# A change to a kernel

A Trainium2 kernel in raw Bass. Each change is traced through the code before it is run; then its result is given, and at the end why.

## The inputs

From the reference program:

~~~python
D_MODEL = 1024
BATCH = 1
SEQ = 256
DEPTH = 1
HEAD_DIM = 64
N_DIFF_HEADS = D_MODEL // HEAD_DIM // 2
DIFF_QK_DIM = HEAD_DIM // 2
N_DIL_HEADS = D_MODEL // HEAD_DIM // 2
N_HEADS_TOTAL = N_DIFF_HEADS + N_DIL_HEADS
MIX_WIDTH = N_HEADS_TOTAL * HEAD_DIM
DIL_PATTERNS = ((128, 1), (512, 4), (2048, 16))
Q_BLOCK = 128
N_EXPERTS = 32
TOP_K = 4
D_FF = D_MODEL
SWIGLU_LIMIT = 7.0
SWIGLU_ALPHA = 1.702
MOE_BLOCK = 256
NORM_EPS = 1e-5
DIFF_Q_COLS = N_DIFF_HEADS * 2 * DIFF_QK_DIM
DIFF_K_COLS = N_DIFF_HEADS * 2 * DIFF_QK_DIM
DIFF_V_COLS = N_DIFF_HEADS * HEAD_DIM
DIL_Q_COLS = N_DIL_HEADS * HEAD_DIM
DIL_K_COLS = N_DIL_HEADS * HEAD_DIM
DIL_V_COLS = N_DIL_HEADS * HEAD_DIM
IN_COLS = DIFF_Q_COLS + DIFF_K_COLS + DIFF_V_COLS + DIL_Q_COLS + DIL_K_COLS + DIL_V_COLS
kernel_name = "hybrid_diffattn_dilated_moe_block"
_drawn_inputs = setup_inputs
def setup_inputs(seed: int = 0) -> dict:
    key = jax.random.key(seed)
    ks = jax.random.split(key, 18)
    f32 = jnp.float32
    nrm = lambda k, shape, scale: jax.random.normal(k, shape, f32) * scale
    return {
        "x": nrm(ks[0], (BATCH, SEQ, D_MODEL), 1.0),
        "attn_norm_w": 1.0 + nrm(ks[1], (DEPTH, D_MODEL), 0.02),
        "w_in": nrm(ks[2], (DEPTH, D_MODEL, IN_COLS), D_MODEL ** -0.5),
        "diff_lambda_q1": nrm(ks[3], (DEPTH, DIFF_QK_DIM), 0.1),
        "diff_lambda_k1": nrm(ks[4], (DEPTH, DIFF_QK_DIM), 0.1),
        "diff_lambda_q2": nrm(ks[5], (DEPTH, DIFF_QK_DIM), 0.1),
        "diff_lambda_k2": nrm(ks[6], (DEPTH, DIFF_QK_DIM), 0.1),
        "diff_subln_w": 1.0 + nrm(ks[7], (DEPTH, HEAD_DIM), 0.02),
        "w_out": nrm(ks[8], (DEPTH, MIX_WIDTH, D_MODEL), MIX_WIDTH ** -0.5),
        "ffn_norm_w": 1.0 + nrm(ks[9], (DEPTH, D_MODEL), 0.02),
        "router_w": nrm(ks[10], (DEPTH, D_MODEL, N_EXPERTS), D_MODEL ** -0.5),
        "router_b": nrm(ks[11], (DEPTH, N_EXPERTS), 0.01),
        "w_gate_up": nrm(ks[12], (DEPTH, N_EXPERTS, D_MODEL, 2 * D_FF), D_MODEL ** -0.5),
        "b_gate_up": nrm(ks[13], (DEPTH, N_EXPERTS, 2 * D_FF), 0.01),
        "w_down": nrm(ks[14], (DEPTH, N_EXPERTS, D_FF, D_MODEL), D_FF ** -0.5),
        "b_down": nrm(ks[15], (DEPTH, N_EXPERTS, D_MODEL), 0.01),
        "final_norm_w": 1.0 + nrm(ks[16], (D_MODEL,), 0.02),
    }
def setup_inputs(seed=0):
    import zlib
    import numpy as np
    out = dict(_drawn_inputs(seed))
    spreads = {}
    factors = {'b_gate_up': 8.0, 'b_down': 8.0, 'final_norm_w': 2.858}
    for name, (base, spread) in spreads.items():
        noise = np.random.default_rng([zlib.crc32(name.encode()), seed]).standard_normal(out[name].shape)
        drawn = base * np.exp(spread * noise) if base else spread * noise
        out[name] = __import__('jax').numpy.asarray(drawn.astype(out[name].dtype))
    for name, factor in factors.items():
        out[name] = (out[name] * factor).astype(out[name].dtype)
    return out
~~~

## The kernel

This version passes the check below. Parts that the changes do not touch are left out, as marked.

~~~python
import numpy as np
import concourse.bass as bass
from concourse import mybir
from concourse.alu_op_type import AluOpType as ALU
from contextlib import ExitStack
F32 = mybir.dt.float32
I32 = mybir.dt.int32
U32 = mybir.dt.uint32
BF16 = mybir.dt.bfloat16
ACT = mybir.ActivationFunctionType
AX = mybir.AxisListType
P = 128
T, D = 256, 1024
TT = T // P
KT = D // P
HD = 64
NH = 8
DK = HD // 2
EPS = 1e-5
LAM_INIT = 0.8 - 0.6
NE, TOPK, FF = 32, 4, 1024
LIMIT, ALPHA = 7.0, 1.702
CAP = 64
PAIRS = NE // 2
ROUNDS = T // CAP
SLOPES = [2.0 ** (-8.0 * (i + 1) / (2 * NH)) for i in range(2 * NH)]
FAR = 1e30
WS = 2048
GUN, DNN = 8, 2
FIRST = 3
SCRATCH = 256
EXTRA = 3
def moe_block(nc, x, attn_norm_w, w_in, lq1, lk1, lq2, lk2, subln_w, w_out, ffn_norm_w, router_w, router_b,
              w_gate_up, b_gate_up, w_down, b_down, final_norm_w, out):
    ctx = ExitStack()
    with ctx:
        def sb(name, shape, dt=F32):
            return ctx.enter_context(nc.sbuf_tensor(name, shape, dt))
        def sem(name):
            return ctx.enter_context(nc.semaphore(name))
        gu_ring = sb("gu_ring", [P, 2 * GUN, WS])
        dn_ring = sb("dn_ring", [P, 2 * DNN, WS])
        xres = sb("xres", [P, TT, D])
        mixed = sb("mixed", [P, 2 * WS + 2048 + 7424])
        hmix = mixed[:, 2 * WS:2 * WS + 2048].rearrange("p (a d) -> p a d", a=TT)
        shared = mixed[:, 2 * WS + 2048:2 * WS + 2048 + 7424]
        dn_odd = mixed[:, 0:4 * WS].rearrange("p (s c) -> p s c", s=4)
        dn_whole = [dn_ring[:, :, :], dn_odd]
        dn_slot = [dn_ring[:, 0:2, :], dn_ring[:, 2:4, :], dn_odd[:, 0:2, :], dn_odd[:, 2:4, :]]
        posm = sb("posm", [P, TT, 2 + NE * ROUNDS + 2])
        gates = sb("gates", [P, TT, NE + 1])
        ident = sb("ident", [P, P])
        iota = sb("iota", [P, CAP])
        prm = sb("prm", [P, 17])
        rb = sb("rb", [P, NE])
        ffn_p = sb("ffn_p", [P, KT])
        ffn_8 = prm[:, 0:KT]
        st = sb("st", [P, 64])
        more_rounds = sb("more_rounds", [P, 1], I32)
        hT = gu_ring[:, 12, :].rearrange("p (k t) -> p k t", k=KT)
        qkT = gu_ring[:, 13:15, :].rearrange("p s (m t) -> p (s m) t", t=T)
        vS = gu_ring[:, 15, :].rearrange("p (a c) -> p a c", a=TT)
        NB = 2 * FF + D
        dn_flat = dn_ring[:, :, :].rearrange("p s c -> p (s c)")
        bias_rows, bias_rest = dn_flat[:, 0:NB], dn_flat[:, 2 * WS:2 * WS + NB]
        def part(a, n):
            return shared[:, a:a + n]
        mixT = part(0, 2048).rearrange("p (k t) -> p k t", k=KT)
        x1T = [part(3584, 1024).rearrange("p (k t) -> p k t", k=KT)] * TT
        scores = [part(2048 + 768 * i, 768).rearrange("p (m j) -> p m j", m=2) for i in range(2)]
        probs = [part(3584 + 384 * i, 384) for i in range(2)]
        probsT = [part(4352, 384), part(2048 + 768 + 384, 384)]
        dist_diff = part(4736, 384)
        dist_dil = part(5120, 384)
        mult = part(5504, 384)
        bias3 = part(5888, NB // 2).bitcast(BF16)
        rw = part(4736, 256).rearrange("p (k e) -> p k e", k=KT)
        diag = part(1536, 256).rearrange("p (a t) -> p a t", a=TT)
        rs_row = part(1792, 256)
        ones_f = part(1280, P)
        tri = part(5120, P // 2).bitcast(BF16)
        ones = part(5120 + P // 2, P // 2).bitcast(BF16)
        lam_rows = part(2048, 4 * DK).rearrange("p (v d) -> p v d", v=4)
        prm_rows = part(3584, P)[0:16, :]
        dist_int = part(4352, 384).bitcast(I32)
        mod_int = part(3584 + P, 384).bitcast(I32)
        sel_k = part(2048, 128).bitcast(BF16).rearrange("p (a k e) -> p a k e", a=TT, k=TOPK)
        selg_k = part(2304, 256).rearrange("p (a k e) -> p a k e", a=TT, k=TOPK)
        chosen = part(2560, TT * NE).rearrange("p (a e) -> p a e", a=TT)
        logits = part(2624, TT * NE).rearrange("p (a e) -> p a e", a=TT)
        slot0 = part(2688, TT * NE).rearrange("p (a e) -> p a e", a=TT)
        logitsT = part(3072, T)
        iota_1 = part(2848, CAP)
        iota_e = part(2752, NE)
        top_v = part(2784, 16).rearrange("p (a k) -> p a k", a=TT)
        top_i = part(2800, 16).bitcast(U32).rearrange("p (a k) -> p a k", a=TT)
        top_f = part(2816, 16).rearrange("p (a k) -> p a k", a=TT)
        top_e = part(2832, 16).rearrange("p (a k) -> p a k", a=TT)
        xg = part(3584, 1024).rearrange("p (k n) -> p k n", k=KT)
        up_t = act_t = part(2560, 512)
        sig_t = actT = part(2048, 512)
        x1_stage = part(2048, D)
        combT = part(3328, 256)
        yrow = part(4608, 512)
        sel = part(5248, 256).rearrange("p (a e n) -> p a e n", a=TT, e=2)
        selg = part(5504, 256).rearrange("p (a e n) -> p a e n", a=TT, e=2)
        bias_sel = [part(5760 + CAP // 2 * i, CAP // 2).bitcast(BF16) for i in range(2)]
        expert_of = part(5824, NE + 1)
        psum = ctx.enter_context(nc.psum_tensor("psum", [P, 8, 512], F32))
        bank = [psum[:, i, :] for i in range(8)]
        x_in = [sem(f"x_in{i}") for i in range(TT)]
        prm_in = sem("prm_in")
        small_in = sem("small_in")
        bias_in = sem("bias_in")
        rw_in = sem("rw_in")
        ffn_in = sem("ffn_in")
        w_in_first = [sem(f"w_in_first{i}") for i in range(2)]
        w_in_in = [sem(f"w_in_in{i}") for i in range(12)]
        w_out_in = [sem(f"w_out_in{i}") for i in range(4)]
        gu_in = [sem(f"gu_in{i}") for i in range(GUN)]
        gu_wide = [sem(f"gu_wide{i}") for i in range(2)]
        dn_wide = [sem(f"dn_wide{i}") for i in range(2)]
        x1_copied = sem("x1_copied")
        x1_turned = sem("x1_turned")
        dn_in = [sem(f"dn_in{i}") for i in range(4)]
        fw_in = sem("fw_in")
        gu_tail = [sem(f"gu_tail{i}") for i in range(5)]
        dn_tail = [sem(f"dn_tail{i}") for i in range(5)]
        gate_done = sem("gate_done")
        out_done = sem("out_done")
        pool_step = sem("pool_step")
        tables = sem("tables")
        tri_made = sem("tri_made")
        filler_made = sem("filler_made")
        dve_step = sem("dve_step")
        sq_done = sem("sq_done")
        x1_done = sem("x1_done")
        x1_ready = sem("x1_ready")
        ms_ready = sem("ms_ready")
        rs_ready = sem("rs_ready")
        consts = sem("consts")
        h_ready = sem("h_ready")
        prmT_done = sem("prmT_done")
        prm_ready = sem("prm_ready")
        bias_split = sem("bias_split")
        hT_done = sem("hT_done")
        hT_ready_v = sem("hT_ready_v")
        hT_ready_a = sem("hT_ready_a")
        diag_ready = sem("diag_ready")
        rs_row_done = sem("rs_row_done")
        ones_made = sem("ones_made")
        dqk_used = sem("dqk_used")
        dv_done = sem("dv_done")
        eq_used = sem("eq_used")
        half_done = sem("half_done")
        ev_used = sem("ev_used")
        qk_ready = sem("qk_ready")
        v_ready = sem("v_ready")
        lam_sum = sem("lam_sum")
        lam_exp = sem("lam_exp")
        scores_done = sem("scores_done")
        scores_read = sem("scores_read")
        max_ready = sem("max_ready")
        exp_done = sem("exp_done")
        probs_ready = sem("probs_ready")
        sums_ready = sem("sums_ready")
        probsT_done = sem("probsT_done")
        probsT_ready = sem("probsT_ready")
        pv_done = sem("pv_done")
        pv_read = sem("pv_read")
        mix_ready = sem("mix_ready")
        mixT_done = sem("mixT_done")
        mixT_ready = sem("mixT_ready")
        w_out_used = sem("w_out_used")
        sub_in = sem("sub_in")
        sub_ready = sem("sub_ready")
        rw_ready = sem("rw_ready")
        counts_done = sem("counts_done")
        x1T_done = sem("x1T_done")
        x1T_ready_v = sem("x1T_ready_v")
        x1T_ready_a = sem("x1T_ready_a")
        logitsT_done = sem("logitsT_done")
        logitsT_ready = sem("logitsT_ready")
        logits_done = sem("logits_done")
        top_ready = sem("top_ready")
        top_exp = sem("top_exp")
        chosen_ready = sem("chosen_ready")
        pos_done = sem("pos_done")
        rounds_ready = sem("rounds_ready")
        sel_ready = sem("sel_ready")
        selg_ready = sem("selg_ready")
        gather_done = sem("gather_done")
        xg_ready = sem("xg_ready")
        gu_used = sem("gu_used")
        dn_used = sem("dn_used")
        sig_ready = sem("sig_ready")
        act_ready = sem("act_ready")
        bias_sel_ready = sem("bias_sel_ready")
        selT_done = sem("selT_done")
        combT_ready = sem("combT_ready")
        actT_done = sem("actT_done")
        actT_ready = sem("actT_ready")
        yrow_ready = sem("yrow_ready")
        dve_loop = sem("dve_loop")
        bias_used = sem("bias_used")
        sig_top = sem("sig_top")
        acc_done = sem("acc_done")
        tok = "b (a p) d -> p (b a) d"
        TURN_AT = {4: 0, 6: 1, 8: 2, 10: 3}
        PAIR_AT = {11: 4, 13: 5, 15: 6}
        DQK, DV = range(2)
        EQ, EK, EV = range(3)
        HALVES = [(c, h, k) for c in (EQ, EK, EV) for h in range(2) for k in range(KT)]
        FILLED = (0, 0, 8, 14, 20, 26, 32, 36, 42, 48)
        OUT = {9: [(0, 1), (0, 0)], 10: [(1, 0)], 11: [(2, 0)], 12: [(3, 0)], 13: [(1, 1)], 14: [(4, 0)], 15: [(5, 0)]}
        block = ctx.enter_context(nc.Block())
        @block.sync
        def _(sp):
            xv = x.rearrange(tok, p=P)
            for a in range(TT):
                sp.dma_start(xres[:, a, :], xv[:, a, :]).then_inc(x_in[a], 16)
            w_in_v = w_in.rearrange("o (k p) c -> p (o k) c", p=P)
            for k in range(2):
                sp.dma_start(gu_ring[:, 0, D * k:D * (k + 1)], w_in_v[:, k, 0:D]).then_inc(w_in_first[k], 16)
            for g in range(3):
                if g == 1:
                    for q in range(3):
                        rows = bias_rows[NE * q:NE * (q + 1), :]
                        sp.dma_start(rows[:, 0:2 * FF], b_gate_up[0, :, :]).then_inc(bias_in, 16)
                        sp.dma_start(rows[:, 2 * FF:NB], b_down[0, :, :]).then_inc(bias_in, 16)
                    for i, v in enumerate((lq1, lk1, lq2, lk2)):
                        sp.dma_start(lam_rows[:, i, :], v.broadcast_to([P, DK])).then_inc(small_in, 16)
                    sp.dma_start(rb[:, :], router_b.broadcast_to([P, NE])).then_inc(small_in, 16)
                for q in range(g == 0, 4):
                    s = 4 * g + q
                    sp.dma_start(gu_ring[:, s, :].rearrange("p (k c) -> p k c", k=2),
                                 w_in_v[:, 2 * q:2 * q + 2, D * g:D * (g + 1)]).then_inc(w_in_in[s], 16)
            w_out_v = w_out.rearrange("o (k p) c -> p (o k) c", p=P)
            gu_v = w_gate_up[0, :, :, :].rearrange("e (q p j) c -> p e q (j c)", p=P, j=2)
            gu_v8 = w_gate_up[0, :, :, :].rearrange("e (p j) c -> p e (j c)", p=P)
            dn_v = w_down[0, :, :, :].rearrange("e (p q k) c -> p e q (k c)", p=P, k=4)
            dn_v8 = w_down[0, :, :, :].rearrange("e (p k) c -> p e (k c)", p=P)
            def load_gu(e, half, q):
                s = 4 * half + q
                w = gu_v[:, e, q, :] if e < 4 else gu_v8[:, e, 2 * WS * q:2 * WS * (q + 1)]
                sp.dma_start(gu_ring[:, 2 * s:2 * s + 2, :].rearrange("p j c -> p (j c)"), w).then_inc(gu_in[s], 16)
            def load_wide(e, half):
                sp.dma_start(gu_ring[:, GUN * half:GUN * (half + 1), :].rearrange("p (e j) c -> p e (j c)", e=1),
                             gu_v8[:, bass.ds(e, 1), :]).then_inc(gu_wide[half], 16)
            def load_dn(e, half, q):
                slot = 2 * half + q
                sp.dma_start(dn_slot[slot].rearrange("p (e j) c -> p e (j c)", e=1),
                             dn_v[:, bass.ds(e, 1), q, :]).then_inc(dn_in[slot], 16)
            for s in range(GUN):
                if s == 2:
                    load_dn(1, 1, 0)
                    sp.wait_ge(bias_split, 1)
                    for q in range(4):
                        sp.dma_start(dn_ring[:, q, :].rearrange("p (k c) -> p k c", k=2),
                                     w_out_v[:, 2 * q:2 * q + 2, :]).then_inc(w_out_in[q], 16)
                if s < 6:
                    sp.wait_ge((dqk_used, eq_used, ev_used)[s // 2], 2 * (s % 2) + 2)
                elif s == 6:
                    sp.wait_ge(ev_used, 4)
                    sp.wait_ge(scores_done, NH)
                else:
                    sp.wait_ge(scores_done, 2 * NH)
                    sp.wait_ge(pv_done, NH)
                    sp.wait_ge(mixT_done, NH)
                load_gu(s // 4, s // 4, s % 4)
            sp.wait_ge(w_out_used, 8)
            load_dn(0, 0, 0)
            sp.wait_ge(w_out_used, 9)
            sp.dma_start(dn_ring[:, 2, :], dn_v[:, 0, 1, 0:WS]).then_inc(dn_in[1], 16)
            sp.wait_ge(x1_done, 2 * TT)
            sp.dma_start(dn_ring[:, 3, :], dn_v[:, 0, 1, WS:2 * WS]).then_inc(dn_in[1], 16)
            sp.wait_ge(sq_done, 1 + TT)
            load_dn(1, 1, 1)
            def gu(e, chunks=range(4)):
                for q in chunks:
                    sp.wait_ge(gu_used, GUN * (e // 2 - 1) + (4 * (e % 2) + q + 1) + EXTRA)
                    load_gu(e, e % 2, q)
            def dn(e):
                for q in range(DNN):
                    sp.wait_ge(dn_used, 2 * (e - 2) + q + 1)
                    load_dn(e, e % 2, q)
            def gu_part(e, k, value):
                sp.wait_ge(gu_used, value)
                sp.dma_start(gu_ring[:, k, :], gu_v[:, e, k // 2, WS * (k % 2):WS * (k % 2 + 1)]).then_inc(gu_in[k // 2], 16)
            for k in range(6):
                gu_part(2, k, k + 1)
            sp.wait_ge(gu_used, 7)
            load_gu(2, 0, 3)
            sp.wait_ge(rounds_ready, 1)
            more = sp.value_load(more_rounds[0:1, 0:1], min_val=0, max_val=ROUNDS - 1)
            gu(3)
            dn(2)
            dn(3)
            gu(4)
            dn(4)
            gu(5)
            dn(5)
            def load_gu_half(j, e, half):
                sp.wait_ge(gu_used, j * GUN + (4 * half + 4 - GUN + EXTRA))
                load_wide(e + half, half)
            def load_dn_both(j, e, half):
                for q in range(DNN):
                    sp.wait_ge(dn_used, j * (2 * DNN) + (DNN * half + q + 1 - 2 * DNN))
                    load_dn(e + half, half, q)
            def load_dn_wide(j, e, half):
                sp.wait_ge(dn_used, j * (2 * DNN) + (DNN * half - DNN))
                sp.dma_start(dn_whole[half].rearrange("p (e s) c -> p e (s c)", e=1),
                             dn_v8[:, bass.ds(e + half, 1), :]).then_inc(dn_wide[half], 16)
            with sp.Fori(0, more * PAIRS + (PAIRS - FIRST - 2)) as i:
                j = i + FIRST
                e = (j % PAIRS) * 2
                for half in range(2):
                    load_gu_half(j, e, half)
                    load_dn_wide(j, e, half)
            def load_gu_late(j, e, half, chunks=range(4)):
                for q in chunks:
                    sp.wait_ge(gu_used, j * GUN + (4 * half + q + 1 - GUN + EXTRA))
                    load_gu(e + half, half, q)
            j = more * PAIRS + (PAIRS - 2)
            for half in range(2):
                load_gu_late(j, NE - 4, half)
                load_dn_both(j, NE - 4, half)
            j = more * PAIRS + (PAIRS - 1)
            load_gu_late(j, NE - 2, 0)
            load_dn_both(j, NE - 2, 0)
            load_gu_late(j, NE - 2, 1, range(2))
            last4 = gu_v8[:, NE - 1, 4 * WS:8 * WS].rearrange("p (j c) -> p j c", j=4)
            sp.wait_ge(gu_used, j * GUN - 1 + EXTRA)
            sp.dma_start(gu_ring[:, 12, :], last4[:, 0, :]).then_inc(gu_tail[0], 16)
            sp.dma_start(gu_ring[:, 13, :], last4[:, 1, :]).then_inc(gu_tail[1], 16)
            sp.wait_ge(gu_used, j * GUN + EXTRA)
            sp.dma_start(gu_ring[:, 14, :], last4[:, 2, :]).then_inc(gu_tail[2], 16)
            sp.dma_start(gu_ring[:, 15, 0:FF], last4[:, 3, 0:FF]).then_inc(gu_tail[3], 16)
            sp.dma_start(gu_ring[:, 15, FF:WS], last4[:, 3, FF:WS]).then_inc(gu_tail[4], 16)
            sp.wait_ge(dn_used, j * (2 * DNN))
            sp.dma_start(dn_odd[:, 0, :], dn_v[:, NE - 1, 0, 0:WS]).then_inc(dn_tail[0], 16)
            sp.dma_start(dn_odd[:, 1, :], dn_v[:, NE - 1, 0, WS:2 * WS]).then_inc(dn_tail[1], 16)
            sp.dma_start(dn_odd[:, 2, :], dn_v[:, NE - 1, 1, 0:WS]).then_inc(dn_tail[2], 16)
            sp.dma_start(dn_odd[:, 3, 0:D], dn_v[:, NE - 1, 1, WS:WS + D]).then_inc(dn_tail[3], 16)
            sp.dma_start(dn_odd[:, 3, D:WS], dn_v[:, NE - 1, 1, WS + D:2 * WS]).then_inc(dn_tail[4], 16)
            sp.wait_ge(gu_used, j * GUN + EXTRA + 1)
            sp.dma_start(gu_ring[:, 0, 0:D], final_norm_w.rearrange("(a d) -> a d", a=1).broadcast_to([P, D]))\
                .then_inc(fw_in, 16)
            out_v = out.rearrange(tok, p=P)
            for a in range(TT):
                sp.wait_ge(h_ready, 2 * a + 1)
                sp.dma_start(out_v[:, a, 0:512], hmix[:, a, 0:512]).then_inc(out_done, 16)
            sp.wait_ge(out_done, 16 * 2 * TT)
        @block.gpsimd
        def _(pool):
            count = [0]
            def link(ins):
                count[0] += 1
                ins.then_inc(pool_step, 1)
                pool.wait_ge(pool_step, count[0])
            def eye(m):
                link(nc.gpsimd.memset(m, 0.0))
                return nc.gpsimd.affine_select(out=m, in_=m, compare_op=ALU.not_equal, fill=1.0, base=0,
                                               pattern=[[-1, P]], channel_multiplier=1)
            eye(ident[:, :]).then_inc(tables, 1)
            nc.gpsimd.memset(ones_f, 1.0).then_inc(ones_made, 1)
            for dst in (dist_diff, dist_int):
                nc.gpsimd.iota(dst[:, T:T + P], pattern=[[-1, P]], base=0, channel_multiplier=1,
                               allow_small_or_imprecise_dtypes=True).then_inc(tables, 1)
                nc.gpsimd.iota(dst[:, 0:T], pattern=[[-1, T]], base=P, channel_multiplier=1,
                               allow_small_or_imprecise_dtypes=True).then_inc(tables, 1)
            nc.gpsimd.iota(iota[:, :], pattern=[[1, CAP]], base=0, channel_multiplier=0,
                           allow_small_or_imprecise_dtypes=True).then_inc(tables, 1)
            def rsqrt(n, src, dst):
                pool.wait_ge(ms_ready, n)
                nc.gpsimd.tensor_tensor(dst, src, st[:, 62:63].broadcast_to(list(dst.shape)), ALU.pow)\
                    .then_inc(rs_ready, 1)
            pool.wait_ge(consts, 1)
            rsqrt(1, st[:, 0:2], st[:, 2:4])
            def norm_probs(g):
                pool.wait_ge(sums_ready, g - NH + 1)
                z = 40 + 2 * (g % 2)
                for c, w, a in ((0, T, 1), (T, P, 0)):
                    pr = probs[g % 2][:, c:c + w]
                    last = nc.gpsimd.tensor_scalar(pr, pr, st[:, z + a:z + a + 1], None, ALU.mult)
                last.then_inc(probs_ready, 1)
            for i in range(NH // 2 - 1):
                rsqrt(2 + i, st[:, 16:20], st[:, 20:24])
            norm_probs(NH)
            norm_probs(NH + 1)
            rsqrt(NH // 2 + 1, st[:, 16:20], st[:, 20:24])
            for g in range(NH + 2, 2 * NH):
                norm_probs(g)
            pool.wait_ge(probs_ready, 2 * NH)
            link(nc.gpsimd.memset(ones, 1.0))
            nc.gpsimd.affine_select(out=tri, in_=ones, compare_op=ALU.is_gt, fill=0.0, base=0,
                                    pattern=[[1, P]], channel_multiplier=-1).then_inc(tri_made, 1)
            for a in range(TT):
                rsqrt(2 + NH // 2 + a, st[:, a:a + 1], st[:, 2 + a:3 + a])
            for a in range(TT):
                rsqrt(4 + NH // 2 + a, st[:, a:a + 1], st[:, 2 + a:3 + a])
        @block.scalar
        def _(act):
            act.dma_start(prm_rows[0:8, :], attn_norm_w.rearrange("o (k p) -> (o k) p", p=P)).then_inc(prm_in, 16)
            act.dma_start(prm_rows[8:16, :], ffn_norm_w.rearrange("o (k p) -> (o k) p", p=P)).then_inc(prm_in, 16)
            def squares(a):
                return nc.scalar.activation(hmix[:, a, :], xres[:, a, :], ACT.Square, accum_out=st[:, a:a + 1])
            act.wait_ge(consts, 1)
            nc.scalar.activation(st[:, 60:61], st[:, 62:63], ACT.Exp)
            act.wait_ge(prm_ready, 1)
            for b, turned in ((0, KT + 2), (2, KT + 6)):
                if b == 2:
                    for a in range(TT):
                        act.wait_ge(x_in[a], 16)
                        last = squares(a)
                    last.then_inc(sq_done, 1)
                act.wait_ge(hT_done, turned)
                for k in (2 * b, 2 * b + 1):
                    nc.scalar.activation(hT[:, k, :], bank[4 + b][:, T * (k % 2):T * (k % 2 + 1)], ACT.Copy,
                                         scale=prm[:, k:k + 1]).then_inc(hT_ready_a, 1)
            act.wait_ge(lam_sum, 1)
            nc.scalar.activation(st[:, 6:8], st[:, 4:6], ACT.Exp).then_inc(lam_exp, 1)
            for i in range(2):
                act.dma_start(prm[HD * i:HD * (i + 1), 16:17], subln_w.rearrange("o d -> d o")).then_inc(sub_in, 16)
            def keep_v(done, n, b0, c0):
                act.wait_ge(done, n)
                act.wait_ge(rs_ready, 1)
                for a in range(TT):
                    last = nc.scalar.activation(vS[:, a, c0:c0 + 512], bank[b0 + a][:, :], ACT.Copy,
                                                scale=st[:, 2 + a:3 + a])
                last.then_inc(v_ready, 1)
            def exps(g):
                act.wait_ge(max_ready, g + 1)
                s = scores[g % 2]
                lo, z = 24 + 4 * (g % 2), 32 + 4 * (g % 2)
                maps = 2 if g < NH else 1
                for c, w, i in ((0, T, 2), (T, P, 0)):
                    for m in range(maps):
                        acc = {"accum_out": st[:, z + i + m:z + i + m + 1]} if g < NH else {}
                        last = nc.scalar.activation(s[:, m, c:c + w], s[:, m, c:c + w], ACT.Exp,
                                                    bias=st[:, lo + i + m:lo + i + m + 1], scale=-1.0, **acc)
                last.then_inc(exp_done, 1)
            def turn_probs(g):
                act.wait_ge(probsT_done, g + 1)
                if g >= NH + 2:
                    act.wait_ge(mixT_done, (g - NH) // 2 + 4)
                elif g >= 1:
                    act.wait_ge(pv_done, min(g, NH))
                nc.scalar.activation(probsT[g % 2 if g >= NH else 0], bank[6][:, 0:384], ACT.Copy).then_inc(probsT_ready, 1)
            def keep_pv(g):
                act.wait_ge(pv_done, g + 1)
                nc.scalar.activation(hmix[:, :, HD * g:HD * (g + 1)],
                                     bank[7][:, 0:P].rearrange("p (a d) -> p a d", a=TT), ACT.Copy).then_inc(pv_read, 1)
            def keep_mixT(kt):
                act.wait_ge(mixT_done, kt + 1)
                if kt == 0:
                    act.wait_ge(sub_ready, 1)
                scale = prm[:, 16:17] if kt < NH // 2 else 1.0
                nc.scalar.activation(mixT[:, kt, :], bank[7][:, P:P + T], ACT.Copy, scale=scale)\
                    .then_inc(mixT_ready, 1)
            exps(0)
            for g in range(2 * NH + 1):
                if g == NH + 1:
                    keep_v(ev_used, 4, 0, 512)
                if g >= 1:
                    turn_probs(g - 1)
                if g in PAIR_AT:
                    keep_mixT(PAIR_AT[g])
                if g in TURN_AT:
                    keep_mixT(TURN_AT[g])
                if g + 1 < 2 * NH:
                    exps(g + 1)
                if g == 0:
                    keep_v(dv_done, 1, 6, 0)
                if 1 <= g <= NH:
                    keep_pv(g - 1)
                if g == NH:
                    act.wait_ge(scores_read, NH)
                    act.dma_start(rw, router_w.rearrange("o (k p) e -> p (o k) e", p=P)).then_inc(rw_in, 16)
                    act.dma_start(ffn_p[:, :].rearrange("p (q j) -> p q j", j=2),
                                  ffn_norm_w.rearrange("o (q p j) -> p (o q) j", p=P, j=2)).then_inc(ffn_in, 16)
            keep_mixT(NH - 1)
            for a in range(TT):
                if a == 1:
                    act.wait_ge(x1T_done, KT + 4)
                    nc.scalar.activation(x1T[1][:, 0:4, :].rearrange("p k t -> p (k t)"), bank[6][:, :], ACT.Copy)\
                        .then_inc(x1T_ready_a, 1)
                act.wait_ge(x1_ready, 2 * a + 2)
                squares(a).then_inc(sq_done, 1)
                if a == 0:
                    act.wait_ge(x1T_done, 4)
                    nc.scalar.activation(x1T[0][:, 0:4, :].rearrange("p k t -> p (k t)"), bank[4][:, :], ACT.Copy)\
                        .then_inc(x1T_ready_a, 1)
                act.wait_ge(top_ready, a + 1)
                nc.scalar.activation(top_e[:, a, 0:TOPK], top_v[:, a, 0:TOPK], ACT.Exp, bias=st[:, 46 + a:47 + a],
                                     accum_out=st[:, 48 + a:49 + a]).then_inc(top_exp, 1)
            act.wait_ge(rounds_ready, 1)
            more = act.value_load(more_rounds[0:1, 0:1], min_val=0, max_val=ROUNDS - 1)
            act.wait_ge(consts, 2)
            nc.scalar.activation(st[:, 61:62], st[:, 61:62], ACT.Sigmoid, scale=ALPHA).then_inc(sig_top, 1)
            def keep_actT(n):
                act.wait_ge(actT_done, n)
                nc.scalar.activation(actT, bank[7][:, :], ACT.Copy).then_inc(actT_ready, 1)
            def keep_y(n):
                act.wait_ge(dn_used, n)
                nc.scalar.activation(yrow, bank[4][:, :], ACT.Copy).then_inc(yrow_ready, 1)
            def keep_comb(n, b=7):
                act.wait_ge(selT_done, n)
                nc.scalar.activation(combT, bank[b][:, 0:T], ACT.Copy).then_inc(combT_ready, 1)
            def expert(j, half, last=False):
                def nth(m, c):
                    return j * (2 * m) + (m * half + c)
# ... lines 513 to 559 left out
        def _(pe):
            mm = nc.tensor.matmul
            def turn(dst, src, rows=P):
                return nc.tensor.transpose(dst, src, ident[0:rows, 0:rows])
# ... lines 564 to 567 left out
            def turn_x(a, k):
                c = T * (k % 2) + P * a
                turn(bank[4 + k // 2][:, c:c + P], xres[:, a, P * k:P * (k + 1)]).then_inc(hT_done, 1)
# ... lines 571 to 646 left out
            def score_pair(g):
                if g == NH:
                    pe.wait_ge(qk_ready, 8)
                pe.wait_ge(scores_read, g)
                heads = [(qkT[HD * m:HD * (m + 1), 4 + g // 2, :], qkT[HD * m:HD * (m + 1), 8 + g // 2, :]) for m in range(2)]
                for m, (q, k) in enumerate(heads):
                    mm(bank[4 + m][:, 0:T], q[:, P:T], k, start=True, stop=True)
                for m, (q, k) in enumerate(heads):
                    mm(bank[4 + m][:, T:T + P], q[:, 0:P], k[:, 0:P], start=True, stop=True).then_inc(scores_done, 1)
            def turn_probs(g):
                pe.wait_ge(probs_ready, g + 1)
                if g == 0:
                    pe.wait_ge(v_ready, 1)
                if g >= 1:
                    pe.wait_ge(probsT_ready, g)
                for b, c in enumerate((0, 1, 2) if g < NH else (1, 2, 0)):
                    last = turn(bank[6][:, P * c:P * (c + 1)], probs[g % 2][:, P * b:P * (b + 1)])
                last.then_inc(probsT_done, 1)
            def pv(g):
                pe.wait_ge(probsT_ready, g + 1)
                if g >= 1:
                    pe.wait_ge(pv_read, g)
                turned = sum(at <= g + 1 for at in TURN_AT)
                if turned:
                    pe.wait_ge(mixT_ready, turned)
                pt = probsT[0]
                v = vS[:, :, HD * g:HD * (g + 1)]
                mm(bank[7][:, 0:HD], pt[:, T:T + P], v[:, 0, :], start=True, stop=True)
                mm(bank[7][:, HD:P], pt[:, 0:P], v[:, 0, :], start=True, stop=False)
                mm(bank[7][:, HD:P], pt[:, P:T], v[:, 1, :], start=False, stop=True).then_inc(pv_done, 1)
            def pv_pair(g):
                if g == NH:
                    pe.wait_ge(v_ready, 2)
                    pe.wait_ge(pv_read, NH)
                pe.wait_ge(probsT_ready, g + 2)
                pe.wait_ge(mixT_ready, g // 2)
                for b in range(2):
                    for m in range(2):
                        last = mm(bank[7][HD * m:HD * (m + 1), P + P * b:P + T], vS[:, b, HD * (g + m):HD * (g + m + 1)],
                                  probsT[m][:, T * b:T + P * b], start=(b == 0), stop=(b == 1), skip_group_check=True)
                last.then_inc(mixT_done, 1)
            def turn_mix(kt, g):
                pe.wait_ge(mix_ready, kt + 1)
                pe.wait_ge(pv_read, min(g - 1, NH))
                if kt >= 1:
                    pe.wait_ge(mixT_ready, kt)
                for a in range(TT):
                    last = turn(bank[7][:, P + P * a:2 * P + P * a], hmix[:, a, P * kt:P * (kt + 1)])
                last.then_inc(mixT_done, 1)
# ... lines 696 to 709 left out
            def out_project(kt, a):
                for c in range(2):
                    out_half(kt, a, c)
# ... lines 713 to 741 left out
            def turn_x1(a, k):
                pe.wait_ge(x1_ready, 2 * a + 1 + k // 4)
                b, c = ((4 + k // 4, P * (k % 4)) if a == 0 else (6, P * k) if k < 4 else (7, P * (k - 4)) if k < 6
                        else (5, P * (k - 6)))
                turn(bank[b][:, c:c + P], xres[:, a, P * k:P * (k + 1)]).then_inc(x1T_done, 1)
# ... lines 747 to 759 left out
            def turn_logits(a):
                pe.wait_ge(logitsT_ready, a + 1)
                turn(bank[2 * a + 1][:, 0:P], logitsT[:, P * a:P * (a + 1)]).then_inc(logits_done, 1)
            def begin_sum(a, c):
                return mm(bank[(0, 5)[a] + c][:, :], ident[:, :], xres[:, a, 512 * c:512 * (c + 1)], start=True,
                          stop=True, skip_group_check=True)
            def count_before(dst, parts):
                for i, (m, a) in enumerate(parts):
                    for k in range(TOPK):
                        last = mm(dst, m, sel_k[:, a, k, :], start=(i == 0 and k == 0),
                                  stop=(i == len(parts) - 1 and k == TOPK - 1))
                return last
# ... lines 772 to 799 left out
            def first_gather(k0):
                b, c0 = (7, 6)[k0 // 2 % 2], 2 * P * (k0 // 4)
                for k in (k0, k0 + 1):
                    c = c0 + P * (k % 2)
                    for a in range(TT):
                        rows = xres[:, a, :].rearrange("t (q p j) -> t q j p", p=P, j=2)[:, k // 2, k % 2, :]
                        last = mm(bank[b][:, c:c + P], rows, sel[:, a, :, :].rearrange("p e n -> p (e n)"),
                                  start=(a == 0), stop=(a == TT - 1))
                last.then_inc(gather_done, 1)
            def gather(v, turned=True):
                pe.wait_ge(sel_ready, v)
                for k in range(KT):
                    b, c = 2 + k // 4, P * (k % 4)
                    for a in range(TT):
                        rows = xres[:, a, P * k:P * (k + 1)]
                        if not turned:
                            rows = xres[:, a, :].rearrange("t (q p j) -> t q j p", p=P, j=2)[:, k // 2, k % 2, :]
                        last = mm(bank[b][:, c:c + P], rows, sel[:, a, :, :].rearrange("p e n -> p (e n)"),
                                  start=(a == 0), stop=(a == TT - 1))
                    if k % 4 == 3:
                        last.then_inc(gather_done, 1)
            def turn_sel(v, b=7):
                pe.wait_ge(selg_ready, v)
                for a in range(TT):
                    last = turn(bank[b][:, P * a:P * (a + 1)], selg[:, a, :, :].rearrange("p e n -> p (e n)"))
                last.then_inc(selT_done, 1)
            def combine(v):
                pe.wait_ge(yrow_ready, v)
                pe.wait_ge(combT_ready, v)
                for a in range(TT):
                    for c in range(2):
                        rows = slice(CAP * c, CAP * (c + 1))
                        last = mm(bank[(0, 5)[a] + c][:, :], combT[rows, P * a:P * (a + 1)], yrow[rows, :], start=False,
                                  stop=True, skip_group_check=True)
                    yield last
            def group(w, c):
                return w.rearrange("p (f g j) -> p g f j", g=2, j=4)[:, c, :, :]
            def add_bias(b, c, col, half):
                return mm(bank[b][CAP * c:CAP * (c + 1), :], bias_sel[half][0:3 * NE, :], bias3[0:3 * NE, col:col + 512],
                          start=True, stop=False, skip_group_check=True)
            def gate_up_bias(v, half, gathered=None, b0=2):
                pe.wait_ge(bias_sel_ready, v)
                for b in range(2):
                    if gathered is not None:
                        pe.wait_ge(xg_ready, gathered * 2 + (b + 1))
                    for c in range(2):
                        mm(bank[b0 + b][CAP * c:CAP * (c + 1), :], bias_sel[half][0:3 * NE, :],
                           group(bias3[0:3 * NE, FF * b:FF * (b + 1)], c), start=True, stop=False, skip_group_check=True)
            def times_gate_up(k, b, half, b0):
                w = gu_ring[:, 8 * half + k, FF * b:FF * (b + 1)]
                for c in range(2):
                    last = mm(bank[b0 + b][CAP * c:CAP * (c + 1), :], xg[:, k, CAP * half:CAP * (half + 1)],
                              group(w, c), start=False, stop=(k == KT - 1),
                              skip_group_check=True)
                return last
            def first_gate_up(ks):
                for k in ks:
                    if k % 2 == 0:
                        pe.wait_ge(xg_ready, k // 2 + 1)
                        pe.wait_ge(gu_in[k // 2], 16)
                    for b in range(2):
                        last = times_gate_up(k, b, 0, 2)
                    if k != 6:
                        last.then_inc(gu_used, 1)
            def parts_more(s):
                return 16 * (s < 3)
            def gate_up(j, half, tail=False, ks=range(KT), b0=2, wide=True, late=0):
                for k in ks:
# ... lines 868 to 870 left out
                    elif tail and k % 2 == 0:
                        pe.wait_ge(gu_in[s], 16 * (FIRST + 2))
                    elif late and k % 2 == 0:
                        pe.wait_ge(gu_in[s], 16 * (FIRST + late) + parts_more(s))
                    elif late:
                        pass
                    elif wide and k == 0:
                        pe.wait_ge(gu_wide[half], j * 16 - 16 * (FIRST - 1))
                    elif not wide and k % 2 == 0:
                        pe.wait_ge(gu_in[s], j * 16 + 16 + parts_more(s))
# ... lines 881 to 888 left out
            def down_wide(j, half):
                pe.wait_ge(dn_wide[half], j * 16 - 16 * (FIRST - 1))
                for k in range(KT):
                    a0 = P * (k % 4) + CAP * (k // 4)
                    for c in range(2):
                        w0 = D * (k % 2) + 512 * c
                        last = mm(bank[4][CAP * c:CAP * (c + 1), :], actT[:, a0:a0 + CAP],
                                  dn_whole[half][:, k // 2, w0:w0 + 512], start=False, stop=(k == KT - 1),
                                  skip_group_check=True)
                    if k % 4 == 3:
                        last.then_inc(dn_used, 1)
            def nth_down(n, half):
                return [(2 * half + q, 16 * (n + (half == 0 and q == 1))) for q in range(DNN)]
# ... lines 902 to 918 left out
            def down_bias(half):
                for c in range(2):
                    last = add_bias(4, c, 2 * FF + 512 * c, half)
                last.then_inc(bias_used, 1)
            def turn_act(v):
                pe.wait_ge(act_ready, v)
                for c in range(4):
                    last = turn(bank[7][:, P * c:P * (c + 1)], act_t.rearrange("n (p k) -> n k p", k=4)[:, c, :])
                last.then_inc(actT_done, 1)
            def expert(j, half, loaded, last_one=False, turned=True):
                def nth(m, c):
                    return j * (2 * m) + (m * half + c)
# ... lines 931 to 972 left out
            pe.wait_ge(x1_turned, TT)
            for j in range(1, FIRST):
                expert(j, 0, nth_down(j + 1, 0))
                gate_up(j, 1, wide=False)
                expert(j, 1, nth_down(j + 1, 1))
                gate_up(j + 1, 0, wide=(j + 1 == FIRST))
            more = pe.value_load(more_rounds[0:1, 0:1], min_val=0, max_val=ROUNDS - 1)
            with pe.Fori(0, more * PAIRS + (PAIRS - FIRST - 3)) as i:
                j = i + FIRST
                expert(j, 0, None)
                gate_up(j, 1)
# ... lines 984 to 990 left out
            j = more * PAIRS + (PAIRS - 2)
            expert(j, 0, nth_down(FIRST + 1, 0))
            gate_up(j, 1, late=1)
            expert(j, 1, nth_down(FIRST + 1, 1))
            gate_up(j + 1, 0, late=2)
            j = more * PAIRS + (PAIRS - 1)
            expert(j, 0, nth_down(FIRST + 2, 0))
            gate_up(j, 1, tail=True)
            expert(j, 1, nth_down(FIRST + 2, 1), last_one=True)
            for last in combine(more * (2 * PAIRS) + 2 * PAIRS):
                last.then_inc(acc_done, 1)
        @block.vector
        def _(dve):
            V = nc.vector
            count = [0]
            def link(ins):
                count[0] += 1
                ins.then_inc(dve_step, 1)
                dve.wait_ge(dve_step, count[0])
# ... lines 1010 to 1013 left out
            def mean_square(rs_count, sums, value):
                dve.wait_ge(sums, value)
                V.tensor_scalar(st[:, 0:2], st[:, 0:2], 1.0 / D, EPS, ALU.mult, ALU.add).then_inc(ms_ready, 1)
                dve.wait_ge(rs_ready, rs_count)
# ... lines 1018 to 1040 left out
            def keep_qk(t0, b, scale):
                V.scalar_tensor_tensor(out=qkT[:, t0:t0 + 2, :], in0=bank[b][:, :].rearrange("p (m t) -> p m t", m=2),
                                       scalar=scale, in1=rs_row.unsqueeze(1).broadcast_to([P, 2, T]), op0=ALU.mult,
                                       op1=ALU.mult).then_inc(qk_ready, 1)
            def rest_of_bias(n):
                rows = slice(NE * (2 - n), 2 * NE)
                link(V.tensor_tensor(bias_rest[rows, :], (bias_rows if n == 2 else bias_rest)[rows, :], bias3[rows, :],
                                     ALU.subtract))
            def bias_part(n):
                rows = slice(NE * (2 - n), 2 * NE)
                return V.tensor_copy(bias3[rows, :], bias_rest[rows, :])
# ... lines 1052 to 1078 left out
            def diff_probs(g):
                dve.wait_ge(exp_done, g + 1)
                s, pr = scores[g % 2], probs[g % 2]
                link(V.reciprocal(st[:, 56:60], st[:, 32 + 4 * (g % 2):36 + 4 * (g % 2)]))
                link(V.tensor_scalar(st[:, 57:60:2], st[:, 57:60:2], st[:, 8:9], None, ALU.mult))
                for c, w, z in ((0, T, 58), (T, P, 56)):
                    p1, p2 = s[:, 0, c:c + w], s[:, 1, c:c + w]
                    link(V.tensor_scalar(p2, p2, st[:, z + 1:z + 2], None, ALU.mult))
                    ins = V.scalar_tensor_tensor(out=pr[:, c:c + w], in0=p1, scalar=st[:, z:z + 1], in1=p2,
                                                 op0=ALU.mult, op1=ALU.subtract)
                ins.then_inc(probs_ready, 1)
            def dil_probs(g):
                dve.wait_ge(exp_done, g + 1)
                if g > NH:
                    dve.wait_ge(sums_ready, g - NH)
                s, pr = scores[g % 2], probs[g % 2]
                dve.wait_ge(probsT_done, g - 1)
                z = 40 + 2 * (g % 2)
                for c, w, a in ((0, T, 1), (T, P, 0)):
                    link(V.scalar_tensor_tensor(out=pr[:, c:c + w], in0=s[:, 0, c:c + w], scalar=1.0,
                                                in1=mult[:, c:c + w], op0=ALU.mult, op1=ALU.mult,
                                                accum_out=st[:, 50 + a:51 + a]))
                V.reciprocal(st[:, z:z + 2], st[:, 50:52]).then_inc(sums_ready, 1)
            def norm_pair(kt):
                dve.wait_ge(pv_read, 2 * kt + 2)
                hv = hmix[:, :, P * kt:P * (kt + 1)]
                sq = posm[:, :, 0:P]
                link(V.tensor_tensor(sq, hv, hv, ALU.mult))
                link(V.tensor_reduce(st[:, 12:16].rearrange("p (a h) -> p a h", a=TT),
                                     sq.rearrange("p a (h d) -> p a h d", d=HD), AX.X, ALU.add))
                V.tensor_scalar(st[:, 16:20], st[:, 12:16], 1.0 / HD, EPS, ALU.mult, ALU.add).then_inc(ms_ready, 1)
                dve.wait_ge(rs_ready, 2 + kt)
                hv4 = hv.rearrange("p a (h d) -> p a h d", d=HD)
                rs = st[:, 20:24].rearrange("p (a h) -> p a h", a=TT).unsqueeze(3).broadcast_to([P, TT, 2, HD])
                V.tensor_tensor(hv4, hv4, rs, ALU.mult).then_inc(mix_ready, 1)
# ... lines 1114 to 1155 left out
            def choose_bias(e, half):
                V.tensor_copy(bias_sel[half][0:3 * NE, :],
                              expert_of[0:3 * NE, bass.ds(e, 1)].broadcast_to([3 * NE, CAP])).then_inc(bias_sel_ready, 1)
            choose_bias(0, 0)
            def add_x1(a):
                for c in range(2):
                    dve.wait_ge(x1_done, 2 * a + c + 1)
                    xs = xres[:, a, 512 * c:512 * (c + 1)]
                    V.tensor_tensor(xs, xs, bank[2 * a + c][:, :], ALU.add).then_inc(x1_ready, 1)
            def keep_x1T(a, turned, b, k0, n):
                dve.wait_ge(x1T_done, turned)
                V.tensor_copy(x1T[a][:, k0:k0 + n, :].rearrange("p k t -> p (k t)"), bank[b][:, 0:P * n])\
                    .then_inc(x1T_ready_v, 1)
            def mean_of(a):
                dve.wait_ge(sq_done, 2 + a)
                V.tensor_scalar(st[:, a:a + 1], st[:, a:a + 1], 1.0 / D, EPS, ALU.mult, ALU.add).then_inc(ms_ready, 1)
            def keep_logits(a):
                dve.wait_ge(logitsT_done, a + 1)
                V.tensor_copy(logitsT[:, P * a:P * (a + 1)], bank[2 * a][:, 0:P]).then_inc(logitsT_ready, 1)
# ... lines 1175 to 1191 left out
            def positions(a):
                dve.wait_ge(pos_done, a + 1)
                link(V.scalar_tensor_tensor(out=slot0[:, a, :], in0=bank[4][:, NE * a:NE * (a + 1)], scalar=1.0,
                                            in1=chosen[:, a, :], op0=ALU.add, op1=ALU.mult))
            def first_sel(a):
                for e in range(2):
                    last = V.tensor_scalar(sel[:, a, e, :], iota_1, slot0[:, a, e:e + 1], st[:, 2 + a:3 + a],
                                           ALU.is_equal, ALU.mult)
                return last
# ... lines 1201 to 1215 left out
            def first_xg(i):
                c = 2 * P * (i // 2)
                dve.wait_ge(gather_done, i + 1)
                V.tensor_tensor(xg[:, 2 * i:2 * i + 2, :], bank[(7, 6)[i % 2]][:, c:c + 2 * P].rearrange("p (k n) -> p k n", k=2),
                                ffn_p[:, 2 * i:2 * i + 2].unsqueeze(2).broadcast_to([P, 2, P]), ALU.mult)\
                    .then_inc(xg_ready, 1)
# ... lines 1222 to 1233 left out
            def one_hot(dst, c, n):
                return V.tensor_tensor(dst, posm[:, :, bass.ds(c, n)].unsqueeze(3).broadcast_to(four),
                                       iota[:, :].unsqueeze(1).unsqueeze(1).broadcast_to(four), ALU.is_equal)
            def choose(pos_c, gate_c, chain):
                chain(one_hot(selg, pos_c, 1))
                V.tensor_tensor(selg, selg, gates[:, :, bass.ds(gate_c, 1)].unsqueeze(3).broadcast_to(four),
                                ALU.mult).then_inc(selg_ready, 1)
            def keep_xg(v, w=ffn_8):
                for b in range(2):
                    dve.wait_ge(gather_done, v * 2 + (b + 1))
                    V.tensor_tensor(xg[:, 4 * b:4 * b + 4, :], bank[2 + b][:, :].rearrange("p (k n) -> p k n", k=4),
                                    w[:, 4 * b:4 * b + 4].unsqueeze(2).broadcast_to([P, 4, P]), ALU.mult)\
                        .then_inc(xg_ready, 1)
# ... lines 1247 to 1261 left out
            STEPS = 7
            def next_sel(j, chain):
                dve.wait_ge(gather_done, j * 2 + 4)
                chain(one_hot(sel, j * 2 + 4, 2))
                flat = sel[:, :, :, :].rearrange("p a e n -> p a (e n)")
                V.tensor_tensor(flat, flat, st[:, 2:4].unsqueeze(2).broadcast_to([P, TT, P]), ALU.mult)\
                    .then_inc(sel_ready, 1)
            def activate(n, chain, b0=2, sig=sig_t):
                chain(V.tensor_scalar(up_t, bank[b0 + 1][:, :], 1.0 - LIMIT, 1.0 + LIMIT, ALU.max, ALU.min))
                dve.wait_ge(sig_ready, n)
                chain(V.scalar_tensor_tensor(out=up_t, in0=bank[b0][:, :], scalar=LIMIT, in1=up_t, op0=ALU.min,
                                             op1=ALU.mult))
                V.scalar_tensor_tensor(out=act_t, in0=sig, scalar=st[:, 61:62], in1=up_t, op0=ALU.min,
                                       op1=ALU.mult).then_inc(act_ready, 1)
            def expert(j, half, chain, last=False, last_pair=False):
                def nth(m, c):
                    return j * (2 * m) + (m * half + c)
# ... lines 1279 to 1292 left out
            def pair(j, last_pair=False):
                at = [0]
                def chain(ins):
                    at[0] += 1
                    ins.then_inc(dve_loop, 1)
                    dve.wait_ge(dve_loop, (j - 1) * STEPS + at[0])
                expert(j, 0, chain, last_pair=last_pair)
                expert(j, 1, chain, last=last_pair, last_pair=last_pair)
# ... lines 1301 to 1322 left out
            def last_mean(a):
                dve.wait_ge(sq_done, 4 + a)
                V.tensor_scalar(st[:, a:a + 1], st[:, a:a + 1], 1.0 / D, EPS, ALU.mult, ALU.add).then_inc(ms_ready, 1)
            def last_norm(a, c):
                dve.wait_ge(rs_ready, 4 + NH // 2 + a)
                V.scalar_tensor_tensor(out=hmix[:, a, 512 * c:512 * (c + 1)], in0=bank[(0, 5)[a] + c][:, :],
                                       scalar=st[:, 2 + a:3 + a], in1=gu_ring[:, 0, 512 * c:512 * (c + 1)],
                                       op0=ALU.mult, op1=ALU.mult).then_inc(h_ready, 1)
# ... lines 1331 to 1337 left out
_INS = ['x', 'attn_norm_w', 'w_in', 'diff_lambda_q1', 'diff_lambda_k1', 'diff_lambda_q2', 'diff_lambda_k2',
        'diff_subln_w', 'w_out', 'ffn_norm_w', 'router_w', 'router_b', 'w_gate_up', 'b_gate_up', 'w_down', 'b_down',
        'final_norm_w']
def kernel(**inputs):
# ... lines 1342 to 1345 left out
    for name in _INS:
        a = np.ascontiguousarray(inputs[name])
        arrays[f"in_{name}_dram"] = a
        args.append(nc.dram_tensor(f"in_{name}_dram", a.shape, mybir.dt.from_np(a.dtype), kind="ExternalInput").ap())
    out = nc.dram_tensor("out_0_dram", (1, T, D), F32, kind="ExternalOutput").ap()
# ... lines 1351 to 1354 left out
~~~

## The check

Each version is built for the chip and then run in the instruction-level simulator with its race detector on. The run must end, and the outputs must be finite and agree with the reference within bounds. A version can fail by a data race, a semaphore race, a deadlock, NaN or inf, wrong values, a read of memory that it has not written, or a refusal by the build. The simulator fills memory that was never written with NaN and refuses most reads of bytes that still belong to an earlier tile.

## Change 1, to the kernel above

~~~diff
--- before.py
+++ after.py
@@ -27,7 +27,7 @@
 FAR = 1e30
 WS = 2048
 GUN, DNN = 8, 2
-FIRST = 3
+FIRST = 4
 SCRATCH = 256
 EXTRA = 3
 def moe_block(nc, x, attn_norm_w, w_in, lq1, lk1, lq2, lk2, subln_w, w_out, ffn_norm_w, router_w, router_b,
@@ -298,8 +298,9 @@
             dn(3)
             gu(4)
             dn(4)
-            gu(5)
-            dn(5)
+            for e in range(5, 2 * FIRST):
+                gu(e)
+                dn(e)
             def load_gu_half(j, e, half):
                 sp.wait_ge(gu_used, j * GUN + (4 * half + 4 - GUN + EXTRA))
                 load_wide(e + half, half)
~~~

### Trace

1. Hunk one: `FIRST` goes from 3 to 4. It enters the SP and PE `Fori` counts and `j = i + FIRST`, the waits on `gu_wide`, `dn_wide`, `gu_in`, the `nth_down(FIRST + ...)` calls, and PE's static `range(1, FIRST)`. Hunk two: on SP, `gu(5); dn(5)` becomes a loop over e = 5, 6, 7. It touches `gu_ring`, `dn_ring`, `dn_odd`, `gu_in`, `dn_in`, and waits on `gu_used`, `dn_used`.

2. Is each expert still loaded once, in order? With PAIRS = 16 and more = 0, static SP loads cover experts 0..7, pairs 0..3. The SP loop runs 16 - 4 - 2 = 10 trips, j = 4..13, and the late code does 14 and 15. Before it was 11 trips, 3..13. With more = 1 there are 26 trips, j = 4..29, then 30 and 31. No gap and no overlap.

3. PE: the static loop does j = 1, 2, 3. The `Fori` runs 16 - 4 - 3 = 9 trips, j = 4..12. The printed tail starts at 14, so 13 falls in lines 984-990, which are left out; the last j before them is 12 under both values of `FIRST`.

4. May `gu(6)` overwrite early? `first_gate_up` gives 7 increments (all k but 6), and the constants imply 4 per later expert, so experts 0..3 total 19. `gu(6)` waits 8*2 + q + 1 + 3 = 20 + q, which is chunk q of expert 4, the previous user of half 0. `gu(7)` waits 24 + q, chunk q of expert 5, after a total of 23. First wide load, j = 4 half 0: 32 + 4 - 8 + 3 = 31 = 7 + 6*4, the end of expert 6. Half 1: 35, the end of expert 7. The slots are free. The exact increment lines of `gate_up` are partly left out, but the old values fit the same count.

5. `dn(6)` waits `2 * (e - 2) + q + 1` = 9 + q: experts 0..3 give 8, so this is expert 4's chunk q. `dn(7)` waits 11 + q, expert 5. The first `load_dn_wide` waits 16 - 2 = 14 for half 0 (experts 0..6 finished) and 16 for half 1 (0..7 finished). Both are closed.

6. Do PE's waits see the right load? For s < 3, `gu_in` has 16 from expert 0, 32 from the split loads of expert 2, 16 from 4 and 16 from 6: 80. `gate_up(3, 0, wide=False)` waits 48 + 16 + 16 = 80. s = 3 has 64 and waits 64. Half 1 has four loads, 64, and waits 64. The `wide=(j + 1 == FIRST)` argument is false for pair 3 and true for pair 4, matching SP's switch.

7. Narrow down loads at j = 3: `nth_down(4, 0)` gives 64 for slot 0 (experts 0, 2, 4, 6) and 80 for slot 1 (expert 0 arrived in two DMAs). Slots 2 and 3: 64 each. All exact.

8. Wide semaphores: at j = 4 the wait is 64 - 48 = 16, the first load. A middle trip, j = 9, gives 96, the sixth. At j = 13 it is 160, the tenth and last. `dn_wide` uses the same formula.

9. Late values: `gu_in` for s < 3 stands at 80 after the static part. Pair 14 adds 16: 96, against `16 * (4 + 1) + 16` = 96. Pair 15 gives 112 = 112. Tail chunks in half 1: 16 * 6 = 96 after six loads. `nth_down(5, 0)` gives 80 and 96, and `nth_down(6, 0)` gives 96 and 112; both match.

10. Could two DMAs in flight share one semaphore so that a wait is met by the wrong one? The Trainium skill's DMA page warns of that. `gu(6)` chunk q is issued only after PE consumed expert 4's chunk, and PE had waited for its full count. The same holds for down slots through `dn_used`. Closed.

11. Does the narrow form put other rows in the ring than the wide form? `gu_v[:, e, q, :] if e < 4 else gu_v8[...]`: experts 6 and 7 take `gu_v8`, with row 8p + j, slice 4096q, exactly the bytes of `load_wide`. `dn_v` rows 8p + 4q + k equal `dn_v8` rows 8p + k, and `dn_slot` pairs are halves of `dn_whole`. The gather layout is thus unchanged.

12. Can the SP order stall? SP issues gu5, dn5, gu6, dn6, gu7, dn7. gu6 needs expert 4's gate/up, which needs loads gu4, dn3 and dn2, all earlier. dn6 needs expert 4's down, from dn4. gu7 needs expert 5's gate/up, loaded by gu5. dn7 needs dn5. No cycle.

13. `expert` and the scalar and vector loops are partly left out; any use of `FIRST` there is unseen. Printed loop code on those engines names pairs by j only. Forecast: a pass. The riskiest access is the first wide load over half 0 after the narrow expert 6, closed by the `gu_used` wait of 31 in `load_gu_half`.

Verdict before the run: it passes the check (chance of passing: 94 in 100).

### Result

The version passed the check. It also gave the right result on a Trainium2 chip.

## Why change 1 passed

A near version deadlocked:

~~~text
DeadlockException: Deadlock detected!
simulate(): machine quiescent with 44 timeline(s) still parked — deadlock:
  core 0 I-1886: parked on SemWait { wait: SyncWait { sync_type: semaphore, id: 125, ant_name: Some("gu_in0"), wait_mode: sem_ge_imm, wait_value: Some(80), wait_reg: None }, receive_overhead_ns: 29 }
  core 0 I-3361: parked on SemWait { wait: SyncWait { sync_type: semaphore, id: 219, ant_name: Some("gu_used"), wait_mode: sem_ge_reg, wait_value: None, wait_reg: Some("DVE_tmp_3358") }, receive_overhead_ns: 7 }
[cut]
~~~

From that version to this one:

~~~diff
--- before.py
+++ after.py
@@ -299,6 +299,7 @@
             gu(4)
             dn(4)
-            gu(5)
-            dn(5)
+            for e in range(5, 2 * FIRST):
+                gu(e)
+                dn(e)
             def load_gu_half(j, e, half):
                 sp.wait_ge(gu_used, j * GUN + (4 * half + 4 - GUN + EXTRA))
~~~

The fragile point is the hand-over from narrow to wide weight loads. With `FIRST = 4`, PE's static loop `for j in range(1, FIRST)` still calls `gate_up(3, 0, wide=False)`, which waits for `gu_in[0]` >= 3*16 + 16 + 16 = 80. The narrow loads supply 16 (expert 0), 32 (expert 2 in two parts), 16 (expert 4) and 16 (expert 6), exactly 80. The last 16 comes only from `for e in range(5, 2 * FIRST):`.

The near version kept `gu(5)` and `dn(5)` alone. `gu_in[0]` then stops at 64, and the message shows an instruction parked on `gu_in0` with value 80. The second line is a register wait on `gu_used`; its register is named `DVE_tmp_3358`, so it is likely a wait of the vector engine, in lines left out. By the printed code SP stops too, at its first `load_gu_half` at j = 4, which needs 31. PE, stuck before expert 6, has given only 7 + 5*4 = 27.

The overwrite side holds too: `gu(6)` waits 20 + q and `dn(6)` waits 9 + q, both the matching chunk of expert 4. The rule comes from the code: static narrow loads must cover every pair that PE reads with narrow waits before the wide loop. The message confirms it.

The trace in hindsight. The forecast was right. Step 6 decided it: 80 against 80 on `gu_in`, the very value the near version never reached. Steps 4, 5, 7, 8, 9 and 12 recount correctly: 31 and 35 for the wide gate loads, 14 and 16 for the down loads, 64 and 80 in `nth_down(4, 0)`, 96 and 112 late. Step 4 rests partly on increment lines of `gate_up` that are left out, and step 3 on an unprinted pair 13; step 13 leaves open any use of `FIRST` in the left-out parts. The pass in the simulator and the right result on the chip settle these doubts for the runs made. The case more = 1 was counted, but no printed result shows that it ran.

To carry over. When a constant moves the boundary between statically issued loads and a loop with other semaphores, recount for the first pair on each side that the loads issued add up to each wait's value, and that each slot's previous reader has finished.
